# A change to a kernel

A Trainium2 kernel in raw Bass. Each change is traced through the code before it is run; then its result is given, and at the end why.

## The inputs

From the reference program:

~~~python
D_MODEL = 1024
BATCH = 1
SEQ = 512
DEPTH = 2
HEAD_DIM = 64
MLA_HEADS = 8
MLA_NOPE = 64
MLA_ROPE = 32
MLA_V = 64
MLA_Q_LORA = 384
MLA_KV_LORA = 256
ROPE_THETA = 10000.0
SWA_HEADS = 8
SWA_KV_HEADS = 2
SWA_WINDOW = 128
REL_BUCKETS = 32
REL_MAX_DIST = 128
FOX_HEADS = 16
D_FF = 4 * D_MODEL
D_PLE = 256
BLOCK_Q = 128
DN_ALPHA = (2 * DEPTH) ** 0.25
DN_BETA = (8 * DEPTH) ** -0.25
NORM_EPS = 1e-5
NEG_INF = -1e30
N_EVEN = (DEPTH + 1) // 2
N_ODD = DEPTH // 2
EVEN_SPLIT = (MLA_Q_LORA, MLA_KV_LORA, MLA_ROPE, SWA_HEADS * HEAD_DIM,
              SWA_KV_HEADS * HEAD_DIM, SWA_KV_HEADS * HEAD_DIM)
EVEN_IN = MLA_Q_LORA + MLA_KV_LORA + MLA_ROPE + (SWA_HEADS + 2 * SWA_KV_HEADS) * HEAD_DIM
EVEN_MIX = MLA_HEADS * MLA_V + SWA_HEADS * HEAD_DIM
ODD_SPLIT = (FOX_HEADS * HEAD_DIM, FOX_HEADS * HEAD_DIM, FOX_HEADS * HEAD_DIM, FOX_HEADS)
ODD_IN = 3 * FOX_HEADS * HEAD_DIM + FOX_HEADS
ODD_MIX = FOX_HEADS * HEAD_DIM
DEPTH_2 = 1
GLA_HEADS = 4
GLA_DK = 64
def setup_inputs(seed=0):
    out = dict(first_inputs(seed))
    for name, value in second_inputs(seed + 1).items():
        if name != "x":
            out[name + "_2"] = value
    return out
def setup_inputs(seed=0):
    import zlib
    import numpy as np
    out = dict(_drawn_inputs(seed))
    spreads = {}
    factors = {'ev_q_norm': 8.0,
     'ev_kv_norm': 8.0,
     'ev_sinks': 32.602,
     'ple_b_gate': 7.487,
     'b_gate_2': 8.0,
     'gla_norm_g_2': 7.882,
     'norm2_g_2': 4.797,
     'norm_f_g_2': 22.575,
     'rel_bias': 3.003}
    for name, (base, spread) in spreads.items():
        noise = np.random.default_rng([zlib.crc32(name.encode()), seed]).standard_normal(out[name].shape)
        drawn = base * np.exp(spread * noise) if base else spread * noise
        out[name] = __import__('jax').numpy.asarray(drawn.astype(out[name].dtype))
    for name, factor in factors.items():
        out[name] = (out[name] * factor).astype(out[name].dtype)
    return out
~~~

## The kernel

This version passes the check below. Parts that the changes do not touch are left out, as marked.

~~~python
from contextlib import ExitStack
import numpy as np
import concourse.bass as bass
from concourse import mybir
F32 = mybir.dt.float32
F32R = mybir.dt.float32r
ALU = mybir.AluOpType
ACT = mybir.ActivationFunctionType
P = 128
S = 512
T = S // P
D = 1024
KD = D // P
# ... lines 14 to 21 left out
HD = 64
MLA_H, SWA_H, FOX_H = 8, 8, 16
ROPE = 32
MLA_SCALE = (HD + ROPE) ** -0.5
Q_LORA, KV_LORA = 384, 256
# ... lines 27 to 34 left out
STAGES = [("cq", 4), ("ckv", 4), ("qs", 4), ("kn", 1), ("uq", 3), ("vm", 1), ("out0", 8),
# ... lines 36 to 38 left out
FIRST, CHUNKS = {}, 0
for _name, _n in STAGES:
    FIRST[_name] = CHUNKS
# ... lines 42 to 50 left out
LATENTS = (3, 4, 0, 1, 2)
# ... lines 52 to 55 left out
def kind_of(h):
    return "mla" if h < MLA_H else "swa" if h < FOX0 else "fox"
def block_order(kind):
    return WINDOW_ORDER if kind == "swa" else CAUSAL_ORDER
def item_slot(h):
    return h % 2 if h < MLA_H else h // 2 % 2
def prob_slots(h):
    return 3 if h < FOX0 else 4
def staged_count(h):
    if h < MLA_H:
        return h
    pair = (h - MLA_H) // 2
    if h < FOX0:
        return MLA_H + 1 + (0, 2, 3, 4)[pair]
    return MLA_H + 5 + 2 * ((h - FOX0) // 2 + 1)
# ... lines 71 to 76 stand in the diff
def out_tile(h):
    return h // 2 if h < FOX0 else (h - FOX0) // 2
class Order:
    def __init__(self, engine, sem):
        self.engine, self.sem, self.n, self.extra = engine, sem, 0, 0
    def __call__(self, instruction):
        self.n += 1
        instruction.then_inc(self.sem, 1)
        self.engine.wait_ge(self.sem, self.n + self.extra)
    def mark(self, instruction):
        self.n += 1
        instruction.then_inc(self.sem, 1)
    def settled(self):
        self.engine.wait_ge(self.sem, self.n + self.extra)
# ... lines 91 to 93 left out
def over_chunks(engine, a, b, body):
# ... lines 95 to 99 left out
    elif n:
# ... lines 101 to 104 left out
def program(nc, d, out):
    ctx = ExitStack()
    with ctx:
        def sb(name, shape, dt=F32, at=ctx):
            return at.enter_context(nc.sbuf_tensor(name, shape, dt))
        def sem(name):
            return ctx.enter_context(nc.semaphore(name))
# ... lines 112 to 117 left out
        IDENT = sb("IDENT", [P, P])
# ... lines 119 to 135 left out
        PS = ctx.enter_context(nc.psum_tensor("PS", [P, 8, S], F32))
        PSF = PS[:, :, :].rearrange("p b n -> p (b n)")
# ... lines 138 to 143 left out
        ROT = sb("ROT", [P, 4, S], at=prepare)
        CQ = sb("CQ", [P, T, Q_LORA + KV_LORA], at=prepare)
# ... lines 146 to 170 left out
        PTH = sb("PTH", [P, 2, 1280], F32R, at=attend)
        PTL = sb("PTL", [P, 2, 1280], F32R, at=attend)
        first = ExitStack()
        PB1 = sb("PB1", [P, 3, 1280], at=first)
        QM = sb("QM", [P, MLA_H, S], at=first)
        KMH = sb("KMH", [P, MLA_H, S], F32R, at=first)
        VM = sb("VM", [P, T, 512], at=first)
        QS = sb("QS", [P, T, S], at=first)
        KS = sb("KS", [P, S], at=first)
        VS = sb("VS", [P, T, P], at=first)
# ... lines 181 to 281 left out
        chunk_used = sem("chunk_used")
        const_landed = sem("const_landed")
        xs_landed = [sem(f"first_input_landed{j}") for j in range(4)]
        x_landed = sem("residual_landed")
        vec_landed = sem("vec_landed")
        gate_landed = sem("gate_landed")
        bias_out = sem("bias_out")
        bias_stored = sem("bias_stored")
        bias_landed = sem("bias_landed")
        idle_made = sem("idle_made")
        consts_made = sem("consts_made")
        xt_hi = sem("xt_hi")
        xt_ready = sem("xt_ready")
        yt_copied = sem("yt_copied")
# ... lines 296 to 301 stand in the diff
        lat_turned = sem("latent_turned")
        lat_hi = sem("latent_hi")
        lat_lo = sem("latent_lo")
        k_rotated = sem("k_rotated")
        k_turned_hi = sem("k_rotated_hi")
        k_turned_lo = sem("k_rotated_lo")
        keys_lo = sem("keys_lo")
        queries_out = sem("queries_out")
        values_out = sem("values_out")
        queries_summed = sem("queries_summed")
        late_rotated = sem("late_rotated")
        plain_out = sem("plain_out")
        first_staged = sem("first_staged")
# ... lines 315 to 317 left out
        masked = sem("masked")
# ... lines 319 to 325 left out
        pt_hi = sem("probs_hi")
        pt_lo = sem("probs_lo")
# ... lines 328 to 383 left out
        ve_own = sem("ve_own")
        pool_own = sem("pool_own")
        block = ctx.enter_context(nc.Block())
        BOUND = [(True, "layer", 0), (True, "layer", 1), (False, None, None), (True, "layer", 2),
# ... lines 388 to 390 left out
        def _(sp):
# ... lines 392 to 401 left out
            def load_row(h):
                if h == FOX0:
                    sp.wait_ge(rows_stored, 16)
                if h >= FOX0 + 2:
                    sp.wait_ge(masked, 4 * (h - 1))
# ... lines 407 to 420 left out
        def _(pool):
            own = Order(pool, pool_own)
            def cut(i, j):
                pool.wait_ge(landed[j % RAW], 16 * (j // RAW + 1) + 16 * i)
                if j >= WS:
                    pool.wait_ge(chunk_used, j - WS + 1 + RAW * i)
# ... lines 427 to 454 left out
            for half, (here, done) in enumerate(((half_landed, half_lo), (landed[0], lo_split))):
# ... lines 456 to 467 left out
            pool.wait_ge(plain_out, 4)
            pool.wait_ge(first_staged, 1)
            stage_mla(1)
            pool.wait_ge(plain_out, 5)
# ... lines 472 to 476 left out
            for s in range(15):
                h = s + 3
                if h < MLA_H:
                    pool.wait_ge(scored, 4 * (h - 1))
                    if h == 4:
                        pool.wait_ge(evac, E_FIRST)
# ... lines 483 to 485 left out
                elif h % 2 == 0 and h < FOX0:
                    pool.wait_ge(scored, 28 if h == MLA_H else 4 * (h - 2))
                    if h < MLA_H + 4:
                        stage_pair(h // 2 % 2, QS[:, (h - MLA_H) // 2, :], KS[:, :])
                    else:
                        stage_queries(h // 2 % 2, QS[:, (h - MLA_H) // 2, :])
                normalise(s + 1)
                p = (s + 1) // 2
                if s % 2 and p < 6:
                    if p >= 2:
                        pool.wait_ge(o_ready, 2 * p - 2)
                    stage_values(p % 2, VM[:, :, p * P:(p + 1) * P] if p < 4 else VS[:, :, :])
            c = FIRST["fox"] + 16
            over_chunks(pool, FIRST["out0"] + WS - 1, c + 3, cut)
            pool.wait_ge(evac, E_FOX - 3)
# ... lines 501 to 508 left out
            pool.wait_ge(evac, E_FOX - 1)
# ... lines 510 to 526 left out
        def _(pe):
            def mm(o, a, b, start, stop):
                return pe.matmul(o, a, b, start=start, stop=stop)
            def occupy(bank, n):
                for _ in range(n):
                    mm(PS[:, bank, :].rearrange("p (t n) -> p t n", t=T), IDLE[:, :],
                       IDLE[:, :].unsqueeze(1).to_broadcast([P, T, P]), True, True)
# ... lines 534 to 540 left out
            def features(c, bank, r=0, new=0, freed=None, late=None, steps=None):
                columns, k_tiles = (0, P, 2 * P, 3 * P), KD
                for k in range(k_tiles):
# ... lines 544 to 548 left out
                    for m, col in enumerate(columns):
# ... lines 550 to 556 left out
                    if k % 2:
                        x.then_inc(chunk_used, 1)
# ... lines 559 to 561 left out
            def tokens(c, bank, h=XTH, l=XTL, k_tiles=KD, new=0, steps=None, freed=None):
                for k in range(k_tiles):
# ... lines 564 to 575 left out
                    if k % 2:
                        x.then_inc(chunk_used, 1)
# ... lines 578 to 580 left out
            def wide(c, r, h, l, first, order=(0, 1, 2, 3), late=None):
# ... lines 582 to 586 left out
                x.then_inc(chunk_used, 1)
            def wide_tile(t, c, h, l, first, last):
                ts = slice(t * P, (t + 1) * P)
                for n in range(2):
                    w = slice(UNIT * n, UNIT * (n + 1))
                    x = mm3(PS[:, 2 * t + n, :], h[:, ts], l[:, ts],
                            WH[:, c % WS, w], WL[:, c % WS, w], first, last)
                return x
            def wide_end(c, a, b, parts_ready=None):
# ... lines 596 to 600 left out
                for t in range(T):
# ... lines 602 to 616 left out
                    x.then_inc(*((tile_done, 1) if t < T - 1 else (chunk_used, 2)))
# ... lines 618 to 622 left out
            def qk(h):
# ... lines 624 to 629 left out
                if h:
                    pe.wait_ge(masked, 4 * h)
                a = 0 if kind == "mla" else HD * (h % 2)
                rows = slice(a, a + (96 if kind == "mla" else HD))
                for step, (i, _) in enumerate(block_order(kind)):
# ... lines 635 to 639 left out
                    if kind == "mla":
                        kh, kl = KMH[rows, h, 0:n], key_lo(h)[rows, 0, 0:n]
                    else:
                        kh, kl = AKH[rows, s, k0:k0 + n], AKL[rows, s, k0:k0 + n]
                    x = mm3(o, AQH[rows, s, q], AQL[rows, s, q], kh, kl, True, kind != "fox")
                    if kind != "fox":
                        x.then_inc(scored, 1)
                    elif step % 2:
                        for j, _ in CAUSAL_ORDER[step - 1:step + 1]:
                            bank, col = CAUSAL_S[j]
                            diagonal = slice(col + j * P, col + (j + 1) * P)
                            x = mm(PS[:, bank, diagonal], IDENT_R[:, :], TRI_R[:, :], False, True)
                            x.then_inc(scored, 1)
            def turn(h):
                window = kind_of(h) == "swa"
# ... lines 655 to 667 stand in the diff
            def pv(h):
                window = kind_of(h) == "swa"
                s, v, bank = h % 2, h // 2 % 2, 6 + h % 2
                pe.wait_ge(pt_lo, h + 1)
                pe.wait_ge(vstaged, vstaged_count(h))
                if h >= 2:
                    pe.wait_ge(o_lo, h - 1)
                if window:
                    for kb in (0, 2, 1, 3):
                        n = min(2, T - kb) * P
                        p = slice(WINDOW_T[kb], WINDOW_T[kb] + n)
                        x = mm3(PS[:, bank, kb * P:kb * P + n], AVH[:, v, kb, :], AVL[:, v, kb, :],
                                PTH[:, s, p], PTL[:, s, p], kb == 0, kb == 3)
                else:
                    for kb in range(T):
                        n = S - kb * P
                        p = slice(CAUSAL_T[kb], CAUSAL_T[kb] + n)
                        x = mm3(PS[:, bank, kb * P:S], AVH[:, v, kb, :], AVL[:, v, kb, :],
                                PTH[:, s, p], PTL[:, s, p], kb == 0, kb == 3)
                x.then_inc(o_ready, 1)
            def attend(first):
                last = first + 15
                if first == 0:
                    occupy(3, 8)
                for h in range(first, last + 1):
                    if h + 2 <= last:
                        qk(h + 2)
                    if h == FOX0:
                        pe.wait_ge(evac, E_FOX)
                    elif h == 0:
                        pe.wait_ge(plain_out, 6)
                        pe.wait_ge(late_rotated, 1)
                    if h == first + 1:
                        if first == 0:
                            pe.wait_ge(plain_out, 7)
                            pe.wait_ge(evac, 5)
                        occupy(7, 5)
# ... lines 705 to 707 left out
                pv(last)
            def boundary(b, embed=None):
                add, kind, n = BOUND[b]
                if kind and not add:
                    pe.wait_ge(emb_z, 16)
                    occupy(4, 8)
                for t in range(T):
                    if kind and add and t >= 2:
                        if kind == "rms":
                            pe.wait_ge(var_ready, 4 * n + t + 1)
                            occupy(2 * t, 8 if t == 2 else 2)
                        elif not embed or t == 2:
                            pe.wait_ge(yt_copied, 5 * b + 1)
                            occupy(0, 7 if t == 2 else 2)
                    elif kind and not add and t:
                        pe.wait_ge(var_ready, 4 * n + t + 1)
                        occupy((2 * t + 4) % 8, 5)
                    if kind and t < T - 1:
                        pe.wait_ge(centred, 3 * n + t + 1)
                    elif kind:
# ... lines 728 to 730 left out
                    if not add and t == 0:
                        pe.wait_ge(emb_z, 16 if kind else 8)
                    src = YN[:, t, :] if kind == "rms" else X[:, t, :]
                    for k in range(KD):
                        o = turned_at(b, t) + P * k
                        x = pe.transpose(PSF[:, o:o + P], src[:, k * P:(k + 1) * P], IDENT[:, :])
# ... lines 737 to 746 left out
                else:
                    pe.wait_ge(yt_copied, 5 * b + 2)
                    occupy(0 if add else 4, 9)
# ... lines 750 to 778 left out
            def embed_tile(c, layer, half, t):
# ... lines 780 to 791 left out
                if t == T - 1:
                    pe.wait_ge(emb_tile, 8 * layer + 4 * half + 4)
                    pe.sem_inc(chunk_used, 1)
            def gate_half(c, new=0, freed=None):
# ... lines 796 to 800 left out
                for k in range(KD - 2):
# ... lines 802 to 809 left out
                    if k % 2:
                        x.then_inc(chunk_used, 1)
# ... lines 812 to 814 left out
                for t in range(T):
                    one(KD - 2, t)
                    x = one(KD - 1, t)
                    x.then_inc(*((gate_summed, 1) if t < T - 1 else (chunk_used, 1)))
# ... lines 819 to 823 left out
            def biases(n):
                pe.wait_ge(evac, 1)
                pe.wait_ge(const_landed, CONST_ALL)
                pe.wait_ge(consts_made, 1)
                if n:
                    pe.wait_ge(bias_out, n)
# ... lines 830 to 835 left out
            occupy(1, 18)
            c = FIRST["cq"]
            def opening(k, a, b, first):
                u = UNIT * (k % 2)
                for t in range(T):
                    ts = slice(t * P, (t + 1) * P)
                    mm(PS[:, 4 + t, 0:Q_LORA], a[:, k, ts], b[:, k // 2, u:u + Q_LORA], first, False)
                w = slice(u + Q_LORA, u + UNIT)
                return mm(PS[:, 0, :], b[:, k // 2, w], a[:, k, :], first, False)
            for ks in ((0,), (1,), (2, 3)):
# ... lines 846 to 858 left out
                if k % 2:
                    x.then_inc(chunk_used, 1)
            for k in range(4, KD):
# ... lines 862 to 865 left out
                for t in range(T):
                    ts = slice(t * P, (t + 1) * P)
                    mm3(PS[:, 4 + t, 0:Q_LORA], XTH[:, k, ts], XTL[:, k, ts],
                        WH[:, cc % WS, u:u + Q_LORA], WL[:, cc % WS, u:u + Q_LORA], k == 0, k == KD - 1)
                w = slice(u + Q_LORA, u + UNIT)
                x = mm3(PS[:, 0, :], WH[:, cc % WS, w], WL[:, cc % WS, w], XTH[:, k, :], XTL[:, k, :],
                        k == 0, k == KD - 1)
                if k % 2:
                    x.then_inc(chunk_used, 1)
            c = FIRST["ckv"]
            for k in range(KD):
                cc, u = c + k // 2, UNIT * (k % 2)
                if k % 2 == 0:
# ... lines 879 to 888 stand in the diff
                if k % 2:
# ... lines 890 to 924 stand in the diff
                if n % 2 == 0:
                    chunk(cc)
                for m in range(4):
                    w = slice(u + P * m, u + P * (m + 1))
                    if n in (3, 4):
                        k, ts = n - 3, slice(P * m, P * (m + 1))
                        x = mm3(PS[:, m, :], CTH[:, 3 + k, ts], CTL[:, 3 + k, ts],
                                WH[:, cc % WS, u:u + UNIT], WL[:, cc % WS, u:u + UNIT], k == 0, k == 1)
                    else:
                        k = n if n < 3 else n - 5
                        x = mm3(PS[:, 4 + m, :], WH[:, cc % WS, w], WL[:, cc % WS, w],
                                CTH[:, k, :], CTL[:, k, :], k == 0, k == 2)
                if n % 2:
                    x.then_inc(chunk_used, 1)
                elif n == 2:
                    x.then_inc(queries_out, 1)
                elif n == 4:
                    x.then_inc(values_out, 1)
# ... lines 943 to 949 stand in the diff
            pe.wait_ge(plain_out, 4)
            pe.wait_ge(evac, 4)
            late_piece(5)
            late_piece(6)
            pe.wait_ge(plain_out, 5)
            qk(0)
            late_piece(7)
            qk(1)
            attend(0)
            def block_end(b, name_out, name_up, name_down, groups, g0, k_tiles, k0):
                outward(FIRST[name_out], 16 if b == 0 else 32)
                boundary(b)
                hidden(FIRST[name_up], groups, g0, b + 2)
# ... lines 963 to 969 left out
            def forget_logits(_):
                pe.wait_ge(evac, 7)
# ... lines 972 to 976 left out
            def turn_logits(_):
                pe.wait_ge(gates_z, 2)
                for t in range(T):
                    x = pe.transpose(PS[:, 1, RANK * t:RANK * (t + 1)], ZT[:, t * P:(t + 1) * P],
                                     IDENT[0:RANK, 0:RANK])
                x.then_inc(gates_logit, 1)
            def forget_sums(_):
                pe.wait_ge(evac, 8)
# ... lines 985 to 999 left out
            pe.wait_ge(evac, 9)
            tokens(chunk0 + 16, 0)
            pe.wait_ge(evac, 10)
            def first_scores(h):
                pe.wait_ge(evac, E_FOX - 1)
# ... lines 1005 to 1013 left out
            def low_rank(_):
                pe.wait_ge(evac, 13)
# ... lines 1016 to 1020 left out
            def gates(_):
                pe.wait_ge(gla_prep, 2)
                for t in range(T):
                    x = mm(PSF[:, 2 * P * t:2 * P * (t + 1)], PAT[0:RANK + 1, t * P:(t + 1) * P],
# ... lines 1025 to 1029 left out
            pe.wait_ge(evac, 14)
# ... lines 1031 to 1037 left out
            def score(t):
                if t == 0:
                    occupy(6, 6)
# ... lines 1041 to 1049 left out
                for p in range(2):
                    x = pe.transpose(PS[:, 5, P * (p + 2):P * (p + 3)], KK[:, p, t * P:(t + 1) * P], IDENT[:, :])
# ... lines 1052 to 1076 left out
            def turn_output(t):
# ... lines 1078 to 1082 left out
                for f in range(GLA_H):
                    x = pe.transpose(PS[:, turned_bank(t), f * P:(f + 1) * P], OT[:, t, f * P:(f + 1) * P], IDENT[:, :])
# ... lines 1085 to 1102 left out
            first_out(3).then_inc(chunk_used, 1)
# ... lines 1104 to 1114 left out
        def _(ve):
            own = Order(ve, ve_own)
            M, A, SUB, MAX, MIN = ALU.mult, ALU.add, ALU.subtract, ALU.max, ALU.min
            def spread(ap, n, at=1):
                shape = list(ap.shape)
                return ap.unsqueeze(at).to_broadcast(shape[:at] + [n] + shape[at:])
            ve.memset(IDLE[:, :].bitcast(F32), 1.0).then_inc(idle_made, 1)
            ve.memset(EPS[:, 0:1], LN_EPS)
            ve.memset(EPS[:, 1:2], RMS_EPS)
            for k in range(2):
                ve.wait_ge(xt_hi, k + 1)
                ve.tensor_tensor(XTL[:, k, :], XS[:, k, :], XTH[:, k, :].bitcast(F32), SUB).then_inc(xt_ready, 1)
            for j in range(1, 4):
                w = slice(2 * j, 2 * j + 2)
                ve.wait_ge(xt_hi, j + 2)
                ve.tensor_tensor(XTL[:, w, :], XS[:, w, :], XTH[:, w, :].bitcast(F32), SUB).then_inc(xt_ready, 2)
            ve.wait_ge(const_landed, CONST_ALL)
            ve.tensor_copy(IDENT_R[:, :], IDENT[:, :])
            ve.tensor_copy(TRI_R[:, :], TRI)
# ... lines 1134 to 1141 stand in the diff
            for n in range(4):
                ve.wait_ge(bias_made, n + 1)
                ve.tensor_scalar(QM[:, 2 * n:2 * n + 2, 0:3 * P], PS[:, 6:8, 0:3 * P], -1.0, None,
# ... lines 1145 to 1154 stand in the diff
                x = ve.bn_stats(CBN[:, T + t, :], CQ[:, t, Q_LORA:])
            own(x)
            for j in range(8):
                x = ve.bn_aggr(CMV[:, j, :], CBN[:, j, :])
            own(x)
            own(ve.tensor_tensor(CMV[:, :, 0], CMV[:, :, 0], CMV[:, :, 0], M))
            ve.tensor_tensor(CMV[:, :, 1], CMV[:, :, 0], CMV[:, :, 1], A).then_inc(lat_sq, 1)
            ve.wait_ge(lat_std, 1)
            own(ve.reciprocal(CRS[:, :], CSTD[:, :]))
            for j in range(8):
# ... lines 1165 to 1174 stand in the diff
            ve.wait_ge(k_turned_hi, 1)
# ... lines 1176 to 1188 stand in the diff
                b, hs = slice(4 + h % 4, 4 + h % 4 + n), slice(h, h + n)
                own.mark(ve.scalar_tensor_tensor(turned_part(h, n), PS[96:P, b, :], -MLA_SCALE,
                                                 spread(rope_s, n), M, M))
                ve.scalar_tensor_tensor(QM[HD:96, hs, :], PS[HD:96, b, :], -MLA_SCALE, spread(rope_k, n),
                                        M, M).then_inc(done, 1)
                own.settled()
            def rope_sum(h, n):
                q = QM[HD:96, h:h + n, :]
                return ve.tensor_tensor(q, q, turned_part(h, n), A)
            ve.wait_ge(queries_out, 1)
            rope(0, 4, evac)
            ve.wait_ge(evac, 4)
            own(rope_sum(0, 2))
            ve.wait_ge(plain_out, 4)
            own(ve.tensor_copy(AQH[0:96, 0, :], QM[0:96, 0, :]))
            ve.tensor_tensor(AQL[0:96, 0, :], QM[0:96, 0, :], AQH[0:96, 0, :].bitcast(F32),
                             SUB).then_inc(first_staged, 1)
            rope_sum(2, 2).then_inc(queries_summed, 1)
            ve.wait_ge(queries_summed, 1)
            def sums(h):
                kind, s = kind_of(h), h % prob_slots(h)
                ve.wait_ge(expd, 4 * (h + 1))
                if kind == "swa":
                    ve.wait_ge(sunk, h - 7)
                    own(ve.tensor_tensor(SM[:, s, :], SM[:, s, :], ES[:, s, :], A))
                ve.reciprocal(SM[:, s, :], SM[:, s, :]).then_inc(summed, 1)
            def mask(h):
# ... lines 1216 to 1218 left out
                elif h >= 3:
# ... lines 1220 to 1222 left out
                for i, in_bank in block_order(kind):
# ... lines 1224 to 1229 left out
                    elif kind == "swa":
# ... lines 1231 to 1234 left out
                    ve.wait_ge(scored, 4 * h + in_bank)
                    x = ve.tensor_tensor_reduce(out=probs(h)[:, at:at + n], in0=PS[:, bank, col:col + n],
                                                in1=other, scale=1.0, scalar=init, op0=A, op1=MIN,
                                                accum_out=MN[:, s, i:i + 1])
                    x.then_inc(masked, 1)
            def exp_bias(h):
                if h >= FOX0:
                    s = h % prob_slots(h)
                    ve.wait_ge(masked, 4 * (h + 1))
                    cq = CTOK[:, :, h - FOX0:h - FOX0 + 1]
                    nb, mn = (v[:, s, :].unsqueeze(2) for v in (NB, MN))
                    own(ve.tensor_tensor(nb, mn, cq, SUB))
                    ve.tensor_tensor(nb, nb, cq, A).then_inc(biased, 1)
# ... lines 1248 to 1254 stand in the diff
                ve.wait_ge(o_hi, h + 1)
                ve.tensor_tensor(XTL[rows, tile, :], PS[rows, 6 + h % 2, :],
                                 XTH[rows, tile, :].bitcast(F32), SUB).then_inc(o_lo, 1)
            def attend(first):
                last = first + 15
                mask(first)
                exp_bias(first)
                if first == 0:
                    sums(first)
                    ve.wait_ge(chunk_used, FIRST["out0"])
                    rope(4, 2, late_rotated)
                mask(first + 1)
                exp_bias(first + 1)
                if first == 0:
                    rope(6, 2, evac)
                    ve.wait_ge(evac, 5)
# ... lines 1271 to 1282 stand in the diff
                    probs_lo(h)
                    if h == 0:
                        ve.wait_ge(late_rotated, 1)
                        rope_sum(4, 4).then_inc(evac, 1)
                        ve.wait_ge(evac, E_FIRST)
                out_lo(last - 1)
                out_lo(last)
            attend(0)
            added = [0]
            def affine(n, t):
                if t < T - 1:
                    ve.wait_ge(centred, 3 * n + t + 1)
                else:
# ... lines 1296 to 1298 left out
            def boundary(b, end, embedding_layer=None):
                add, kind, n = BOUND[b]
                layer = kind == "layer"
                def residual(t):
                    if add:
                        if t < T - 1:
                            ve.wait_ge(tile_done, 3 * added[0] + t + 1)
                        else:
                            ve.wait_ge(chunk_used, end)
                        a = ALPHA if layer else 1.0
                        if layer:
                            sums = PSF[:, D * t:D * (t + 1)]
# ... lines 1311 to 1314 left out
                        else:
                            ve.scalar_tensor_tensor(X[:, t, :], X[:, t, :], a, PSF[:, D * t:D * (t + 1)],
# ... lines 1317 to 1321 left out
                def normed_tile(t):
                    x, scale_t, done = X[:, t, :], RSTD[:, t:t + 1], last_centred if t == T - 1 else centred
                    if layer:
                        ve.tensor_scalar(x, PSF[:, D * t:D * (t + 1)], MV[:, t, 0:1], scale_t,
                                         A, M).then_inc(done, 1)
                    elif b < 7:
# ... lines 1328 to 1336 left out
                if kind:
                    for t in range(T):
                        residual(t)
                        if t and add:
                            scale(t - 1)
                    scale(T - 1)
                if b < 7:
                    for k in range(KD):
                        if k == 0:
# ... lines 1346 to 1349 left out
                            elif kind:
                                own(ve.tensor_scalar(YT[:, 0, :], YT[:, 0, :], GAINS[:, n, 0:1], None, M))
                        elif kind:
# ... lines 1353 to 1364 left out
                added[0] += add
            def squares(c, r0, g, r):
                ve.wait_ge(chunk_used, c + 4 * (g + 1) + 8 * r)
# ... lines 1368 to 1401 left out
            def split_hidden(c, k_tiles):
                with ve.Fori(0, k_tiles // 2 - 1) as r:
                    own.extra = 2 * r
                    for k in (2, 3):
                        ve.wait_ge(chunk_used, c + k - 1 + 2 * r)
# ... lines 1407 to 1419 left out
            def embedding(c, layer, b):
                for half in range(2):
                    w = slice(UNIT * half, UNIT * (half + 1))
                    n = 8 * layer + 4 * half
                    for t in range(T):
                        if t < T - 1:
                            ve.wait_ge(gate_summed, 6 * layer + 3 * half + t + 1)
                        else:
                            ve.wait_ge(chunk_used, c + 4 * half + 5)
# ... lines 1429 to 1464 left out
            ve.wait_ge(chunk_used, c + 4)
            ve.tensor_scalar(QF[:, 0:4, :], PS[:, 0:4, :], -HD ** -0.5, None, M).then_inc(evac, 1)
# ... lines 1467 to 1475 left out
            ve.wait_ge(chunk_used, c + 8)
            ve.tensor_scalar(QF[:, 4:8, :], PS[:, 4:8, :], -HD ** -0.5, None, M).then_inc(evac, 1)
# ... lines 1478 to 1480 left out
            ve.wait_ge(chunk_used, c + 12)
            ve.tensor_copy(KF[:, 0:4, :], PS[:, 0:4, :]).then_inc(evac, 1)
            ve.wait_ge(chunk_used, c + 16)
            ve.tensor_copy(KF[:, 4:8, :], PS[:, 4:8, :]).then_inc(evac, 1)
            ve.wait_ge(chunk_used, c + 20)
            ve.tensor_copy(VF[:, :, 0:UNIT], PS[:, 0:4, :]).then_inc(evac, 1)
# ... lines 1487 to 1502 left out
            ve.wait_ge(chunk_used, c + 4)
            ve.tensor_scalar(QG[:, :, :], PS[:, 0:2, :], DK ** -0.5, None, M)
            ve.tensor_copy(KG[:, :, :], PS[:, 2:4, :]).then_inc(evac, 1)
# ... lines 1506 to 1510 left out
            own(ve.tensor_copy(gl, PSF[:, 0:T * 2 * P]))
            x = ve.scalar_tensor_tensor(ga, gl, -1.0, gl, M, MAX)
            x.then_inc(gla_prep, 1)
            ve.wait_ge(chunk_used, c + 8)
            own(ve.tensor_copy(VH[:, :, :], PS[:, 4:8, :]))
            ve.tensor_tensor(VL[:, :, :], PS[:, 4:8, :], VH[:, :, :].bitcast(F32), SUB).then_inc(evac, 1)
# ... lines 1517 to 1527 left out
            for n, (o, src) in enumerate(((QI, QG), (KI, KG))):
# ... lines 1529 to 1630 left out
        def _(act):
# ... lines 1632 to 1640 left out
            for k, here in enumerate((xs_half, xs_landed[0])):
                act.wait_ge(here, 16)
                act.copy(XTH[:, k, :], XS[:, k, :]).then_inc(xt_hi, 1)
            for j in range(1, 4):
                w = slice(2 * j, 2 * j + 2)
                act.wait_ge(xs_landed[j], 16)
                act.copy(XTH[:, w, :], XS[:, w, :]).then_inc(xt_hi, 1)
            act.wait_ge(landed[2], 16)
            act.wait_ge(hi_split, 4)
            act.wait_ge(chunk_used, 1)
            act.copy(WH[:, 0, :], RW[:, 2, :]).then_inc(hi_split, 2)
            load(ONEHOT[:, :], d["onehot"], const_landed)
            load(REL[:, :], d["rel"], const_landed)
            load(IDENT[:, :], d["ident"], const_landed)
# ... lines 1655 to 1660 left out
            load(SINK[:, :], d["sinks"].to_broadcast([P, SWA_H]), const_landed)
            load(X[:, :, :], d["x"], x_landed)
            act.wait_ge(bias_out, 4)
            act.dma_start(d["bias_rows"], QM[:, :, 0:3 * P]).then_inc(bias_stored, 16)
            act.wait_ge(bias_stored, 16)
            load(BIAS[:, :, :], d["bias_skew"], bias_landed)
            act.wait_ge(k_rotated, 1)
            act.copy(KMH[HD:96, 0, :], ROT[HD:96, 2, :]).then_inc(k_turned_hi, 1)
            act.wait_ge(lat_sq, 1)
            act.activation(CSTD[:, :], CMV[:, :, 1], F.Sqrt, bias=EPS[:, 0:1]).then_inc(lat_std, 1)
            def spread_key(o, i, n):
                return act.copy(o, i.bitcast(F32).unsqueeze(1).to_broadcast([96 - HD, n, S]))
            act.wait_ge(k_turned_hi, 1)
            spread_key(KMH[HD:96, 1:, :], KMH[HD:96, 0, :], MLA_H - 1)
# ... lines 1675 to 1686 stand in the diff
            act.wait_ge(queries_out, 1)
            queries(0, 4)
            act.wait_ge(values_out, 1)
            act.copy(VM[:, :, :], PS[:, 0:4, :]).then_inc(plain_out, 1)
            def exps(h):
                kind, s = kind_of(h), h % prob_slots(h)
                at = (WINDOW_AT + [896]) if kind == "swa" else (CAUSAL_AT + [1280])
                bias = NB if kind == "fox" else MN
                if kind == "fox":
                    act.wait_ge(biased, h + 1 - FOX0)
                for done, (i, _) in enumerate(block_order(kind)):
                    if kind != "fox":
                        act.wait_ge(masked, 4 * h + done + 1)
                    p = probs(h)[:, at[i]:at[i + 1]]
                    act.activation(p, p, F.Exp, bias=bias[:, s, i:i + 1], scale=-1.0,
                                   accum_out=SM[:, s, i:i + 1]).then_inc(expd, 1)
                if kind == "swa":
                    g = swa_head(h)
                    act.activation(ES[:, s, :], MN[:, s, :], F.Exp, bias=SINK[:, g:g + 1]).then_inc(sunk, 1)
            def normalise_last(h):
                if h < MLA_H:
                    act.wait_ge(summed, h + 1)
                    p = probs(h)[:, CAUSAL_AT[T - 1]:1280]
                    act.activation(p, p, F.Copy,
                                   scale=SM[:, h % prob_slots(h), T - 1:T]).then_inc(last_normed, 1)
            def probs_hi(h):
                n = 896 if kind_of(h) == "swa" else 1280
# ... lines 1714 to 1720 stand in the diff
                act.copy(XTH[rows, tile, :], PS[rows, 6 + h % 2, :]).then_inc(o_hi, 1)
            def attend(first):
                last = first + 15
                exps(first)
                if first == 0:
                    normalise_last(first)
                    act.wait_ge(chunk_used, FIRST["out0"])
                    queries(4, 2)
                exps(first + 1)
                if first == 0:
                    queries(6, 2)
                else:
                    act.wait_ge(chunk_used, FIRST["fox"] + 24)
                    act.copy(VF[:, :, UNIT:], PS[:, 4:8, :]).then_inc(evac, 1)
                for h in range(first, last + 1):
# ... lines 1736 to 1739 left out
                    if h + 2 <= last:
                        exps(h + 2)
                out_hi(last - 1)
                out_hi(last)
# ... lines 1744 to 1749 left out
            def boundary(b):
                add, kind, n = BOUND[b]
                layer = kind == "layer"
                def deviation(t):
                    act.wait_ge(var_ready, 4 * n + t + 1)
                    if layer:
                        own(act.activation(YN[:, t, :], PSF[:, D * t:D * (t + 1)], F.Square,
                                           bias=MV[:, t, 0:1], accum_out=MV[:, t, 1:2]))
                    else:
                        own(act.activation(YN[:, t, :], X[:, t, :], F.Square, accum_out=MV[:, t, 1:2]))
                    act.activation(STD[:, t:t + 1], MV[:, t, 1:2], F.Sqrt, scale=1.0 / D,
                                   bias=EPS[:, 0 if layer else 1:1 if layer else 2]).then_inc(std_ready, 1)
                def copy_out(t, ks=slice(0, KD)):
                    act.wait_ge(x_turned, 4 * b + t + 1)
# ... lines 1764 to 1776 stand in the diff
                        for k in range(1, KD):
                            if k == 2:
                                copy_out(T - 1, slice(KD // 2, KD))
                                act.wait_ge(yt_copied, 5 * b + 5)
                            y = YT[:, k, :]
                            if layer:
                                x = act.activation(y, y, F.Identity, bias=BIASES[:, n, k:k + 1],
                                                   scale=GAINS[:, n, k:k + 1])
                            else:
                                x = act.activation(y, y, F.Copy, scale=GAINS[:, n, k:k + 1])
                            x.then_inc(yt_ready, 1)
                    else:
                        copy_out(T - 1, slice(KD // 2, KD))
            def embedding_inputs(layer, tiles_split):
# ... lines 1791 to 1794 left out
                act.copy(EH[:, :, :], ER[:, :, :]).then_inc(emb_hi, 1)
# ... lines 1796 to 1836 left out
            act.wait_ge(chunk_used, FIRST["gla"] + 12)
# ... lines 1838 to 1845 left out
            def copy_banks(o, chunks):
                act.wait_ge(chunk_used, chunks)
                for m in range(4):
                    act.copy(o[:, m, :], PS[:, m, :]).then_inc(mix_out, 1)
            def query_parts(t):
# ... lines 1851 to 1853 left out
                for e in range(2):
                    k = slice(GCH * e, GCH * (e + 1))
                    act.copy(QEH[:, e, :, k], QIH[:, :, k].bitcast(F32))
                    x = act.copy(QEL[:, e, :, k], QIL[:, :, k].bitcast(F32))
                x.then_inc(gla_parts, 1)
            def output_out(t):
                act.wait_ge(gla_out, t + 1)
                act.copy(OT[:, t, :], PS[:, 6, :]).then_inc(out_copied, 1)
# ... lines 1862 to 1864 left out
            def output_hi(t):
                act.wait_ge(out_turned, t + 1)
                act.copy(OH[:, :, t * P:(t + 1) * P],
# ... lines 1868 to 1891 left out
            for f in range(T):
                act.wait_ge(conv_done, f + 1)
                act.copy(XTH[:, 4 + f, :], CV[:, f, :]).then_inc(conv_hi, 1)
            boundary(6)
            vectors(7)
            def gate(g, bank, r):
                if g:
                    act.wait_ge(relued, 16 + g + 2 * r)
                act.wait_ge(chunk_used, FIRST["ffn"] + 4 * (g + 1) + 8 * r)
# ... lines 1901 to 1913 left out
def stream_of(i):
    w = i["ev_w_in"][0]
    c_q, c_kv, k_r, q_s, k_s, v_s = np.split(w, np.cumsum([Q_LORA, KV_LORA, ROPE, 512, P]), axis=1)
    swap = lambda v: np.concatenate([v[..., ROPE // 2:], v[..., :ROPE // 2]], -1)
    pairs = lambda v, ax: np.take(v, [j for p in range(4) for j in (p, p + 4)], axis=ax)
    q_s = pairs(q_s.reshape(D, SWA_H, HD), 1).reshape(D, 512)
# ... lines 1920 to 1922 left out
    uq = i["ev_w_uq"][0].reshape(Q_LORA, MLA_H, HD + ROPE)
    uq = np.concatenate([uq, swap(uq[..., HD:])], -1).reshape(Q_LORA, MLA_H * P)
    ukv = i["ev_w_ukv"][0].reshape(KV_LORA, MLA_H, 2, HD)
    uq, values = by_group(uq), by_group(ukv[:, :, 1].reshape(KV_LORA, 512))
    parts += [by_group(ukv[:, :, 0].reshape(KV_LORA, 512)), uq[:3], values, uq[3:]]
    wo = i["ev_w_out"][0]
    wo = np.concatenate([wo[:512], pairs(wo[512:].reshape(SWA_H, HD, D), 0).reshape(512, D)], 0)
# ... lines 1930 to 2008 left out
~~~

## The check

Each version is built for the chip and then run in the instruction-level simulator with its race detector on. The run must end, and the outputs must be finite and agree with the reference within bounds. A version can fail by a data race, a semaphore race, a deadlock, NaN or inf, wrong values, a read of memory that it has not written, or a refusal by the build. The simulator fills memory that was never written with NaN and refuses most reads of bytes that still belong to an earlier tile. The race detector takes semaphore waits and drains, with what follows from them, as order. Queue order serves between TensorE's matmuls and transposes, except in the row-tile case below; on another engine it does not order a compute instruction's write after an earlier compute instruction's read, whatever the distance. It also counts as data races, when nothing orders them, two engines on one PSUM bank and 32-partition quadrant, reads included; two matmuls from different row tiles of one tiling mode into one bank and quadrant; and two Pool instructions in which different Q7 cores both read or both write the same 16 partitions, the cores being counted from each operand's start partition. A wait on an engine's compute instruction covers its earlier compute instructions. Most reads of SBUF or PSUM bytes last written under another tensor's name are refused, padding included.

## Change 1, to the kernel above

~~~diff
--- before.py
+++ after.py
@@ -71,6 +71,8 @@
 def vstaged_count(h):
     pair = h // 2
     return min(pair + 1, 6) if h < FOX0 else pair - 1
+def turned_col(h):
+    return 0 if h % 16 == 14 else 3 * S
 def swa_head(h):
     j = (h - MLA_H) // 2
     return j + 4 * (h % 2)
@@ -296,6 +298,7 @@
         yt_ready = sem("yt_ready")
         bias_made = sem("bias_made")
         evac = sem("evacuated")
+        bank_out = sem("first_banks_out")
         lat_sq = sem("latent_squares")
         lat_std = sem("latent_std")
         lat_normed = sem("latent_normed")
@@ -655,13 +658,15 @@
                 pe.wait_ge(normed, h + 1)
                 if h < MLA_H:
                     pe.wait_ge(last_normed, h + 1)
-                if h:
-                    pe.wait_ge(pt_lo, h)
+                if h % 16 == 14:
+                    pe.wait_ge(masked, 4 * (h + 2))
+                elif h:
+                    pe.wait_ge(pt_lo, h - 1 if h % 16 == 15 else h)
                 at, to = (WINDOW_AT, WINDOW_T) if window else (CAUSAL_AT, CAUSAL_T)
                 for i in range(T):
                     k0 = max(0, i - 1) if window else 0
                     for kb in range(k0, i + 1):
-                        o = 3 * S + to[kb] + P * (i - kb)
+                        o = turned_col(h) + to[kb] + P * (i - kb)
                         p = at[i] + P * (kb - k0)
                         x = pe.transpose(PSF[:, o:o + P], probs(h)[:, p:p + P], IDENT[:, :])
                 x.then_inc(turned, 1)
@@ -879,10 +884,12 @@
                     chunk(cc)
                 for t in range(T):
                     if k == 0 and t == 3:
-                        pe.wait_ge(evac, 1)
+                        pe.wait_ge(bank_out, 1)
                     ts = slice(t * P, (t + 1) * P)
                     mm3(PS[:, 1 + t, 0:384], XTH[:, k, ts], XTL[:, k, ts],
                         WH[:, cc % WS, u:u + 384], WL[:, cc % WS, u:u + 384], k == 0, k == KD - 1)
+                if k == 0:
+                    pe.wait_ge(bank_out, 2)
                 w = slice(u + 320, u + 448)
                 x = mm3(PS[:, 5, :], WH[:, cc % WS, w], WL[:, cc % WS, w], XTH[:, k, :], XTL[:, k, :],
                         k == 0, k == KD - 1)
@@ -890,35 +897,42 @@
                     x.then_inc(chunk_used, 1)
                     biases(k // 2)
             c = FIRST["qs"]
-            occupy(0, 4)
-            pe.wait_ge(bias_out, 4)
+            def turn_latent(n):
+                f = LATENTS[n]
+                for t in range(T):
+                    x = pe.transpose(PS[:, 2 + n, t * P:(t + 1) * P], CQ[:, t, f * P:(f + 1) * P], IDENT[:, :])
+                x.then_inc(lat_turned, 1)
             for k in range(KD):
                 cc, u = c + k // 2, UNIT * (k % 2)
                 if k % 2 == 0:
                     chunk(cc)
-                for m in range(4):
-                    if k == 0 and m == 3:
-                        pe.wait_ge(evac, 2)
+                for m in (2, 0, 1, 3) if k == 0 else range(4):
+                    if k == 0 and m == 0:
+                        pe.wait_ge(bias_out, 4)
+                    elif k == 0 and m == 3:
+                        pe.wait_ge(bank_out, 3)
                     w = slice(u + P * m, u + P * (m + 1))
                     x = mm3(PS[:, (6 + m) % 8, :], WH[:, cc % WS, w], WL[:, cc % WS, w],
                             XTH[:, k, :], XTL[:, k, :], k == 0, k == KD - 1)
                 if k % 2:
                     x.then_inc(chunk_used, 1)
-            pe.wait_ge(evac, 2)
-            pe.wait_ge(lat_normed, 1)
-            for n, f in enumerate(LATENTS):
-                if n == 4:
-                    pe.wait_ge(evac, 3)
-                for t in range(T):
-                    x = pe.transpose(PS[:, 2 + n, t * P:(t + 1) * P], CQ[:, t, f * P:(f + 1) * P], IDENT[:, :])
-                x.then_inc(lat_turned, 1)
+                if k == 5:
+                    pe.wait_ge(evac, 2)
+                    pe.wait_ge(lat_normed, 1)
+                    for n in range(4):
+                        turn_latent(n)
             pe.wait_ge(lat_lo, 2)
             chunk(FIRST["kn"])
             for k in range(2):
-                for m in range(4):
+                for m in (2, 3, 0, 1):
+                    if k == 0 and m == 0:
+                        pe.wait_ge(bank_out, 4)
                     w = slice(UNIT * k + P * m, UNIT * k + P * (m + 1))
                     x = mm3(PS[:, m, :], WH[:, FIRST["kn"] % WS, w], WL[:, FIRST["kn"] % WS, w],
                             CTH[:, 3 + k, :], CTL[:, 3 + k, :], k == 0, k == 1)
+                if k == 0:
+                    pe.wait_ge(evac, 3)
+                    turn_latent(4)
             x.then_inc(chunk_used, 1)
             def late_piece(n):
                 cc, u = FIRST["uq"] + n // 2, UNIT * (n % 2)
@@ -943,7 +957,7 @@
             pe.wait_ge(lat_lo, 5)
             for n in range(3):
                 late_piece(n)
-            pe.wait_ge(plain_out, 3)
+            pe.wait_ge(plain_out, 2)
             pe.wait_ge(keys_lo, 4)
             late_piece(3)
             late_piece(4)
@@ -1134,8 +1148,10 @@
             ve.tensor_copy(CHUNKTRI_R[:, :], CHUNKTRI[:, :])
             ve.tensor_scalar(NSINK[:, :], SINK[:, :], -1.0, None, M).then_inc(consts_made, 1)
             ve.wait_ge(chunk_used, FIRST["ckv"])
-            ve.tensor_copy(KS[:, :], PS[:, 0, :])
-            ve.tensor_copy(CQ[:, :, 0:Q_LORA], PS[:, 4:8, 0:Q_LORA]).then_inc(evac, 1)
+            ve.tensor_copy(CQ[:, 0, 0:Q_LORA], PS[:, 4, 0:Q_LORA]).then_inc(bank_out, 1)
+            ve.tensor_copy(CQ[:, 1, 0:Q_LORA], PS[:, 5, 0:Q_LORA]).then_inc(bank_out, 1)
+            ve.tensor_copy(CQ[:, 2:, 0:Q_LORA], PS[:, 6:8, 0:Q_LORA])
+            ve.tensor_copy(KS[:, :], PS[:, 0, :]).then_inc(evac, 1)
             ve.wait_ge(evac, 1)
             for t in range(T):
                 ve.bn_stats(CBN[:, t, :], CQ[:, t, 0:Q_LORA])
@@ -1145,10 +1161,12 @@
                                  M).then_inc(bias_out, 1)
             ve.wait_ge(chunk_used, FIRST["qs"])
             rope_k, rope_s = ROPET[HD:96, :], ROPET[96:P, :]
-            ve.tensor_copy(VS[:, :, :], PS[:, 1:5, KV_LORA:384])
+            ve.tensor_copy(VS[:, 0, :], PS[:, 1, KV_LORA:384])
+            ve.tensor_copy(CQ[:, 0, Q_LORA:], PS[:, 1, 0:KV_LORA]).then_inc(bank_out, 1)
+            ve.tensor_copy(VS[:, 1:, :], PS[:, 2:5, KV_LORA:384])
             ve.tensor_tensor(ROT[HD:96, 0, :], PS[HD:96, 5, :], rope_k, M)
             ve.tensor_tensor(ROT[HD:96, 1, :], PS[96:P, 5, :], rope_s, M)
-            ve.tensor_copy(CQ[:, :, Q_LORA:], PS[:, 1:5, 0:KV_LORA]).then_inc(evac, 1)
+            ve.tensor_copy(CQ[:, 1:, Q_LORA:], PS[:, 2:5, 0:KV_LORA]).then_inc(evac, 1)
             ve.wait_ge(evac, 2)
             ve.tensor_tensor(ROT[HD:96, 2, :], ROT[HD:96, 0, :], ROT[HD:96, 1, :], A).then_inc(k_rotated, 1)
             for t in range(T):
@@ -1165,10 +1183,11 @@
                 w = slice(0, Q_LORA) if j < T else slice(Q_LORA, Q_LORA + KV_LORA)
                 x = ve.tensor_scalar(CQ[:, j % T, w], CQ[:, j % T, w], CRS[:, j:j + 1], None, M)
             x.then_inc(lat_normed, 1)
-            ve.wait_ge(chunk_used, FIRST["kn"])
-            ve.tensor_scalar(QS[:, 2:4, :], PS[:, 0:2, :], -HD ** -0.5, None, M)
-            ve.tensor_scalar(QS[:, 0:2, :], PS[:, 6:8, :], -HD ** -0.5, None, M).then_inc(evac, 1)
             for n, f in enumerate(LATENTS):
+                if n == 4:
+                    ve.wait_ge(chunk_used, FIRST["kn"])
+                    ve.tensor_scalar(QS[:, 2:4, :], PS[:, 0:2, :], -HD ** -0.5, None, M).then_inc(bank_out, 1)
+                    ve.tensor_scalar(QS[:, 0:2, :], PS[:, 6:8, :], -HD ** -0.5, None, M).then_inc(evac, 1)
                 ve.wait_ge(lat_hi, n + 1)
                 ve.scalar_tensor_tensor(CTL[:, f, :], PS[:, 2 + n, :], GAIN[:, f:f + 1],
                                         CTH[:, f, :].bitcast(F32), M, SUB).then_inc(lat_lo, 1)
@@ -1176,13 +1195,12 @@
             ve.tensor_tensor(key_lo(0)[HD:96, 0, :], ROT[HD:96, 2, :], KMH[HD:96, 0, :].bitcast(F32),
                              SUB).then_inc(k_turned_lo, 1)
             for e in range(2):
-                ve.wait_ge(plain_out, 2 + e)
+                ve.wait_ge(plain_out, 1 + e)
                 for m in range(0, T, 2):
                     h = 2 * m + e
                     ve.tensor_tensor(key_lo(h, 3)[0:HD, 0::2, :], PS[HD * e:HD * (e + 1), m:m + 2, :],
                                      KMH[0:HD, h:h + 3:2, :].bitcast(F32), SUB).then_inc(keys_lo, 1)
             ve.wait_ge(bias_landed, 16)
-            ve.wait_ge(plain_out, 1)
             def turned_part(h, n):
                 return ROT[HD:96, h % 4:h % 4 + n, :]
             def rope(h, n, done):
@@ -1248,7 +1266,7 @@
             def probs_lo(h):
                 n = 896 if kind_of(h) == "swa" else 1280
                 ve.wait_ge(pt_hi, h + 1)
-                ve.tensor_tensor(PTL[:, h % 2, 0:n], PSF[:, 3 * S:3 * S + n],
+                ve.tensor_tensor(PTL[:, h % 2, 0:n], PSF[:, turned_col(h):turned_col(h) + n],
                                  PTH[:, h % 2, 0:n].bitcast(F32), SUB).then_inc(pt_lo, 1)
             def out_lo(h):
                 rows, tile = slice(HD * (h % 2), HD * (h % 2 + 1)), out_tile(h)
@@ -1271,12 +1289,13 @@
                 else:
                     sums(first)
                 for h in range(first, last + 1):
-                    if h + 1 < MLA_H:
+                    early = h + 1 < MLA_H or h + 2 >= last
+                    if early and h < last:
                         sums(h + 1)
                     if h + 2 <= last:
                         mask(h + 2)
                         exp_bias(h + 2)
-                    if MLA_H <= h + 1 <= last:
+                    if not early:
                         sums(h + 1)
                     if h >= first + 2:
                         out_lo(h - 2)
@@ -1675,12 +1694,12 @@
             for n, f in enumerate(LATENTS):
                 act.wait_ge(lat_turned, n + 1)
                 act.activation(CTH[:, f, :], PS[:, 2 + n, :], F.Copy, scale=GAIN[:, f:f + 1]).then_inc(lat_hi, 1)
+            act.wait_ge(chunk_used, FIRST["uq"])
+            for e in range(2):
+                act.copy(KMH[0:HD, e::2, :], PS[HD * e:HD * (e + 1), 0:4, :]).then_inc(plain_out, 1)
             act.wait_ge(k_turned_lo, 1)
             spread_key(XTH[HD:96, T + 1:, :], key_lo(0)[HD:96, 0, :], T - 1)
             spread_key(XTL[HD:96, T:, :], key_lo(0)[HD:96, 0, :], T).then_inc(plain_out, 1)
-            act.wait_ge(chunk_used, FIRST["uq"])
-            for e in range(2):
-                act.copy(KMH[0:HD, e::2, :], PS[HD * e:HD * (e + 1), 0:4, :]).then_inc(plain_out, 1)
             def queries(h, n):
                 b = slice(4 + h % 4, 4 + h % 4 + n)
                 act.activation(QM[0:HD, h:h + n, :], PS[0:HD, b, :], F.Copy, scale=-MLA_SCALE).then_inc(plain_out, 1)
@@ -1714,7 +1733,7 @@
                 act.wait_ge(turned, h + 1)
                 if h >= 2:
                     act.wait_ge(o_ready, h - 1)
-                act.copy(PTH[:, h % 2, 0:n], PSF[:, 3 * S:3 * S + n]).then_inc(pt_hi, 1)
+                act.copy(PTH[:, h % 2, 0:n], PSF[:, turned_col(h):turned_col(h) + n]).then_inc(pt_hi, 1)
             def out_hi(h):
                 rows, tile = slice(HD * (h % 2), HD * (h % 2 + 1)), out_tile(h)
                 act.wait_ge(o_ready, h + 1)
@@ -1764,13 +1783,15 @@
                     o = turned_at(b, t)
                     src = PSF[:, o:o + D].rearrange("p (k n) -> p k n", k=KD)
                     act.copy(YT[:, ks, t * P:(t + 1) * P], src[:, ks, :]).then_inc(yt_copied, 1)
+                first_copy = T if kind and not add else 2
                 for t in range(T):
                     if kind:
                         deviation(t)
-                    if b < 7 and t >= 2:
+                    if b < 7 and t >= first_copy:
                         copy_out(t - 2)
                 if b < 7:
-                    copy_out(T - 2)
+                    for t in range(T - 1) if first_copy == T else (T - 2,):
+                        copy_out(t)
                     copy_out(T - 1, slice(0, KD // 2))
                     if kind:
                         act.wait_ge(yt_copied, 5 * b + 4)
~~~

### Trace

1. Hunks in order.
- New `turned_col(h)`: 0 for h = 14 and 30, else `3 * S`.
- New semaphore `bank_out`.
- PE `turn`: h%16 = 14 waits `masked` 4(h+2) and writes PSF from column 0; h%16 = 15 waits `pt_lo` h-1.
- PE ckv: `bank_out` 1 before bank 4, `bank_out` 2 before bank 5.
- PE qs: `occupy(0, 4)` removed; k = 0 order (2,0,1,3); `turn_latent` 0..3 after k = 5; kn order (2,3,0,1) with `bank_out` 4; `turn_latent(4)` after kn k = 0.
- PE late pieces: `plain_out` 3 becomes 2.
- VE: cq and ckv evacuations split, three `bank_out` increments; QS copies moved into the latent loop, fourth increment; `plain_out` 1+e; `plain_out` 1 wait removed; `probs_lo` column; `sums` order.
- ACT: KMH copies moved before the `spread_key` pair; `probs_hi` column; `copy_out` order.

2. ckv stage. VE waits `chunk_used` FIRST["ckv"], copies bank 4 (`bank_out` = 1), bank 5 (= 2), banks 6:8, bank 0 (`evac` = 1). PE writes banks 1..3 as before, bank 4 after 1, bank 5 after 2. `biases` writes banks 6:8 after its own `pe.wait_ge(evac, 1)`. Each bank is covered by its wait.

3. qs stage, k = 0. m = 2 is bank (6+2)%8 = 0; its last reader, the KS copy, raised `evac` 1, which PE met in `biases(0)`. m = 0, 1 are banks 6, 7, after `bias_out` 4. m = 3 is bank 1, after `bank_out` 3, which sits on the `CQ[:, 0, Q_LORA:]` copy and covers the earlier `VS[:, 0, :]` copy. VE meanwhile reads banks 2:5 and 5, which qs does not write.

4. Latent transposes after k = 5. Banks 2, 3, 4, 5, after `evac` 2 (last ckv copy) and `lat_normed` 1 (CQ scaled). The open qs groups lie in banks 6, 7, 0, 1, so no start flag clears their bits. Does `lat_normed` depend on the end of qs? Its chain is `chunk_used` FIRST["qs"], `lat_sq`, ACT `lat_std`; ACT reaches that after `bias_landed` is issued and `k_rotated`, all earlier than qs. No cycle.

5. kn stage. VE at n = 4 waits `chunk_used` FIRST["kn"] = 12, reads banks 0:2 (`bank_out` = 4), banks 6:8 (`evac` = 3), then waits `lat_hi` 5. PE waits `lat_lo` 2, which frees banks 2, 3 (VE reads for n = 0, 1, each after ACT's `lat_hi`) and gives CTH/CTL rows 3, 4. Banks 0, 1 follow `bank_out` 4; `turn_latent(4)` into bank 6 follows `evac` 3. VE needs `lat_lo` 1..4 only from `lat_turned` 1..4, issued earlier. The chain ends; the late pieces rewrite banks 4..7 only after `pe.wait_ge(lat_lo, 5)`.

6. `plain_out` renumbered. Before: 1 = last `spread_key`, 2, 3 = KMH copies. After: 1, 2 = KMH copies, 3 = spread, 4 = `queries(0, 4)`, 5 = VM copy. VE's `1 + e` and PE's 2 match the KMH copies. All increments come from ACT in one sequence, so each count names one instruction.

7. Spread writes into `XTH[HD:96, T + 1:, :]` and `XTL[HD:96, T:, :]`, whose last readers are the qs matmuls. ACT now passes `chunk_used` FIRST["uq"] first, an increment on a matmul later than qs; the Trainium skill, page "TensorE: Matmul & The Clock Gate", states matmuls complete in program order. VE's write to `key_lo(0)[HD:96]` follows `chunk_used` FIRST["kn"]. PE reads the spread keys in `qk` after `plain_out` 4 and 5, which cover 3. The body of `key_lo` is left out.

8. The removed `ve.wait_ge(plain_out, 1)`. It stood before `rope` and covered the earlier ACT instructions. `rope(0, 4)` writes `ROT[HD:96, 0:4]`; ACT's read of `ROT[HD:96, 2]` is covered by `k_turned_hi` 1, and `plain_out` 1+e covers the first spread. VE's own read of `ROT[HD:96, 2, :]` for `key_lo(0)` raises `k_turned_lo`. Is the later ROT write ordered after that read?

9. Before the change: read, `k_turned_lo`, ACT wait, spread, `plain_out` 1, VE wait. After: ACT waits `k_turned_lo` only after the KMH copies, so `plain_out` 1 and 2 no longer follow it, and VE does not wait for 3 before `rope`. Same-engine order does not put a write after an earlier read here. The remaining waits before `rope(0, 4)` are `bias_landed` 16 (issued early, unrelated) and `queries_out` 1. That comes from `late_piece(2)`, preceded on PE by `lat_lo` 5 only; those VE increments precede the ROT read in the VE queue. `keys_lo` 4, which would cover the read, is waited by PE after `late_piece(2)`. No `own.settled()` stands between the read and the write: the first comes at the end of `rope`. `chunk(cc)` waits on weight splits from Pool and ACT; the printed Pool lines wait on `plain_out` only later, after the cuts. So the write `turned_part(0, 4)` and the read of ROT slot 2 on VectorE have no order: a write-after-read race, independent of timing.

10. `turn(14)`. `masked` 64 means heads 0..15 are masked, so the score banks are read out. It writes 896 columns from 0: banks 0, 1. VE raises `masked` 64 in trip h = 13, before `turn(14)` is needed. `turn(15)` writes banks 3, 4 after `pt_lo` 14, the reads of head 13. `pv(14)` needs PTH slot 0, guarded by `o_ready` 13 on ACT. For h = 30: `masked` 128, 1280 columns, banks 0..2; `turn(31)` after `pt_lo` 30. Later writers of banks 0..2 follow `pv(last)`, which waits `pt_lo` last+1. Other users of those banks in `exps` are none: it works on SBUF.

11. `sums` order, first = 0, last = 15. h = 0..6 early; h = 7..12 late; h = 13: `sums(14)` before `mask(15)`; h = 14: `sums(15)`; h = 15: none. Each head once, in order. `sums(14)` waits `expd` 60; ACT issues `exps(14)` in trip 12 after `masked` 57..60 (or `biased`), raised in VE trip 12. ACT's earlier `probs_hi(12)` needs only `turn(12)`. No cycle from the printed lines; lines 1736 to 1739 are left out.

12. `copy_out` with `kind and not add`: t = 0, 1, 2 follow all deviations, then the two halves of t = 3, five increments as before. PE's `var_ready` waits might need `std_ready`, which now comes earlier. No fault.

13. Weighing. Banks, counts and accumulation groups close in steps 2 to 7 and 10 to 12. Step 9 leaves one unordered pair: the read of `ROT[HD:96, 2, :]` and the write by `rope(0, 4, evac)`, whose order went with the swap on ACT and the removed wait. The forecast is a data race in SBUF, before the first attention head.

Verdict before the run: it fails with a data race (chance of passing: 10 in 100).

### Result

The version failed with a data race.

~~~text
RaceCondition: Single-core race (core 0)
WRITE(ROT) without proper synchronization with prior op READ(ROT) which is DVE instruction #62, but this WRITE is only synchronized with DVE instructions through #61.
Prior Instruction I-8470 : DVE TensorTensor wait:S[k_rotated_hi]>=1 out=[dt.float32r@XTH_set+264192:[[4096, 32], [1, 512]]] in=[dt.float32@ROT_set+132096:[[2048, 32], [1, 512]], dt.float32@KMH_set+262144:[[4096, 32], [1, 512]]] op=AluOpType.subtract  update:S[k_rotated_lo]++1
Current Instruction I-8479 : DVE TensorScalarPtr wait:S[queries_out]>=1 out=[dt.float32@ROT_set+131072:[[2048, 32], [1, 2048]]] in=[dt.float32@PS_set+395264:[[4096, 32], [1, 2048]], -0.10206207261596575, dt.float32@ROPET_set+49152:[[512, 32], [0, 4], [1, 512]]] op0=AluOpType.mult reverse0=False op1=AluOpType.mult reverse1=False apply_transpose=False is_tensor_scalar_addr=False is_scalar_tensor_tensor=True is_tensor_tensor_scan=False negate_second_output=False  update:S[ve_own]++1
~~~

## Trying a fix

Step 9 found this fault: I-8470 is the `key_lo(0)` read of ROT slot 2, VectorE instruction 62; I-8479 is the first write of `rope(0, 4, evac)`, ordered only through 61. VectorE has to meet `k_turned_lo` before `rope`; restoring `plain_out` 3 would wait for the spreads too.

~~~diff
--- before.py
+++ after.py
@@ -1202,4 +1202,5 @@
                                      KMH[0:HD, h:h + 3:2, :].bitcast(F32), SUB).then_inc(keys_lo, 1)
             ve.wait_ge(bias_landed, 16)
+            ve.wait_ge(k_turned_lo, 1)
             def turned_part(h, n):
                 return ROT[HD:96, h % 4:h % 4 + n, :]
~~~

The read itself raises `k_turned_lo` to 1, and the wait stands before every `rope` write, so the read and the earlier VectorE reads of ROT slots 0 and 1 are ordered first. The producer precedes the wait on VectorE and needs only `k_turned_hi`, so no cycle arises and no count changes. The remaining risk is a hidden second fault in the early `turn(14)`, the `sums` order or the `copy_out` order, where some lines are left out. Chance of passing: 85 in 100.

The patched version passed the check.

The pass confirms that ordering `rope` after the `key_lo(0)` read clears the reported race and that no second fault the check can see was behind it; the patched version was not run on a chip. It cures the fault with the one missing order and keeps the whole change. Putting ScalarE's `act.wait_ge(k_turned_lo, 1)` before the KMH copies should serve too, untested, but would make those copies wait for the read as well.

## Why change 1 failed

The deciding rule is the check's: outside TensorE, queue order does not order a compute instruction's write after an earlier compute instruction's read. Before the change, all three `plain_out` increments that VectorE waited for before `rope(0, 4, evac)` (1, 2 and 3) came after ScalarE's `k_turned_lo` wait, so each of those waits protected these lines. The swap on ScalarE, together with VectorE's waits going from `2 + e` to `1 + e`, took that order away; the removed wait, kept at count 1, would name the first KMH copy after the swap and would not restore it. The added wait rests on the reading instruction's own completion, a true ordering.

On a chip (not run) harm is unsettled. The Trainium skill, page "VectorE: DVE Perf Modes", measures stale same-engine read-after-write; this is write-after-read, with four VectorE subtracts in between.

The trace in hindsight. Step 9 decided it; step 8 raised the question. Step 13 shares the loss of order between the swap and the removed wait, but the swap together with VectorE's waits going from `2 + e` to `1 + e` accounts for it. Step 11's "needs only `turn(12)`" is too narrow: `probs_hi` also has `act.wait_ge(o_ready, h - 1)`, which for head 12 asks for `o_ready` 11. Step 9 rested on left-out lines for `chunk(cc)` and the Pool cuts; the message settles that doubt, since it finds the write ordered only up to the instruction before the read. Steps 7, 10 and 11 leaned on left-out lines (`key_lo`, the score banks, the ScalarE attend loop); the patched version passes the check, so they hid no second fault that it can see.

To carry over. When a change reorders the increments of a counted semaphore or drops a wait, list what each old count covered through other engines, including an engine's own earlier reads of a buffer it later rewrites. Confirm that each such read is still ordered before the rewrite, by a wait or a drain; between TensorE instructions queue order serves, except across row tiles.
